# A change to a kernel

A Trainium2 kernel in raw Bass. Each change is traced through the code before it is run; then its result is given, and at the end why.

## The inputs

From the reference program:

~~~python
D_MODEL = 1024
BATCH = 1
SEQ = 256
DEPTH = 1
CONV_DIM = D_MODEL
CONV_WIDTH = 3
N_HEADS = 16
HEAD_DIM = 64
ATTN_DIM = N_HEADS * HEAD_DIM
MOBA_BLOCK = 256
TOP_BLOCKS = 3
Q_CHUNK = 32
ROPE_THETA = 10000.0
IN_PROJ_DIM = 3 * CONV_DIM + 3 * ATTN_DIM + 2 * D_MODEL
N_EXPERTS = 32
TOP_K = 4
D_FF = D_MODEL
SWIGLU_LIMIT = 7.0
SWIGLU_ALPHA = 1.702
MOE_BLOCK = 128
EPS = 1e-5
kernel_name = "hybrid_gated_conv_moba_moe_block"
_drawn_inputs = setup_inputs
def setup_inputs(seed: int = 0) -> dict:
    key = jax.random.key(seed)
    ks = jax.random.split(key, 16)
    f32 = jnp.float32
    nrm = lambda k, shape, fan_in: jax.random.normal(k, shape, f32) * (fan_in ** -0.5)
    return {
        "x": jax.random.normal(ks[0], (BATCH, SEQ, D_MODEL), f32),
        "norm_mix_g": 1.0 + 0.02 * jax.random.normal(ks[1], (D_MODEL,), f32),
        "w_in": nrm(ks[2], (D_MODEL, IN_PROJ_DIM), D_MODEL),
        "conv_w": nrm(ks[3], (CONV_WIDTH, CONV_DIM), CONV_WIDTH),
        "w_conv_out": nrm(ks[4], (CONV_DIM, D_MODEL), CONV_DIM),
        "w_attn_out": nrm(ks[5], (ATTN_DIM, D_MODEL), ATTN_DIM),
        "w_out": nrm(ks[6], (D_MODEL, D_MODEL), D_MODEL),
        "norm_ffn_g": 1.0 + 0.02 * jax.random.normal(ks[7], (D_MODEL,), f32),
        "router_w": nrm(ks[8], (D_MODEL, N_EXPERTS), D_MODEL),
        "router_b": 0.01 * jax.random.normal(ks[9], (N_EXPERTS,), f32),
        "w_gate_up": nrm(ks[10], (N_EXPERTS, D_MODEL, 2 * D_FF), D_MODEL),
        "b_gate_up": 0.02 * jax.random.normal(ks[11], (N_EXPERTS, 2 * D_FF), f32),
        "w_down": nrm(ks[12], (N_EXPERTS, D_FF, D_MODEL), D_FF),
        "b_down": 0.02 * jax.random.normal(ks[13], (N_EXPERTS, D_MODEL), f32),
        "norm_final_g": 1.0 + 0.02 * jax.random.normal(ks[14], (D_MODEL,), f32),
    }
def setup_inputs(seed=0):
    import zlib
    import numpy as np
    out = dict(_drawn_inputs(seed))
    spreads = {}
    factors = {'b_gate_up': 5.658, 'b_down': 6.434, 'norm_final_g': 2.879}
    for name, (base, spread) in spreads.items():
        noise = np.random.default_rng([zlib.crc32(name.encode()), seed]).standard_normal(out[name].shape)
        drawn = base * np.exp(spread * noise) if base else spread * noise
        out[name] = __import__('jax').numpy.asarray(drawn.astype(out[name].dtype))
    for name, factor in factors.items():
        out[name] = (out[name] * factor).astype(out[name].dtype)
    return out
~~~

## The kernel

This version passes the check below. Parts that the changes do not touch are left out, as marked.

~~~python
from contextlib import ExitStack
import numpy as np
import concourse.bass as bass
from concourse import mybir
F32 = mybir.dt.float32
F32R = mybir.dt.float32r
I32 = mybir.dt.int32
ALU = mybir.AluOpType
ACT = mybir.ActivationFunctionType
AX_X = mybir.AxisListType.X
P = 128
D = 1024
SEQ = 256
HEADS = 16
HEAD_DIM = 64
EXPERTS = 32
TOP_K = 4
D_FF = 1024
EPS = 1e-5
SWIGLU_LIMIT = 7.0
SWIGLU_ALPHA = 1.702
ROPE_THETA = 10000.0
SCALE = HEAD_DIM ** -0.5
KC = D // P
TT = SEQ // P
HALF = 512
PAIRS = HEADS // 2
COLS = 256
UNIT = KC * COLS
RING = 8
AHEAD = 2
SLOTS = 64
FIRST_SLOT = 0
PASSES = (FIRST_SLOT + SEQ + SLOTS - 1) // SLOTS
MASKED = -3.0e38
BUSY_START, BUSY_FEAT, BUSY_LAST, BUSY_STEP, BUSY_TOP, BUSY_SLOTS = 30, 8, 6, 3, 8, 4
ROUTE_STEPS = 2
GROUPS = [("q", 3 * D), ("k", 4 * D), ("v", 5 * D), ("conv_c", D), ("conv_x", 2 * D), ("conv_b", 0),
          ("gate_conv", 6 * D), ("gate_attn", 7 * D)]
PER_GROUP = D // COLS
IN_UNITS = [(g, i, c0 + i * COLS) for g, c0 in GROUPS for i in range(PER_GROUP)]
OUT_UNITS = [(g, i, i * COLS) for g in ("conv_out", "attn_out", "w_out") for i in range(PER_GROUP)]
MIX_UNITS = IN_UNITS + OUT_UNITS
N_MIX = len(MIX_UNITS)
ATTN_FROM = 3 * PER_GROUP
GU_UNITS = KC
DOWN_UNITS = KC // 2
EXPERT_UNITS = GU_UNITS + DOWN_UNITS
LATE = 6
OWN = 3
FIRST_EXPERTS = 3
PAD = -3.4e38
TAKEN = 3.4e38
BY_ACT = ("q", "k", "v", "conv_c", "gate_conv", "gate_attn")
TABLE = {}
# ... lines 56 to 60 left out
TABLE_COLS = _at
def constants():
    t = np.zeros((P, TABLE_COLS), np.float32)
    def put(name, a):
        lo, hi = TABLE[name]
        t[:, lo:hi] = a
# ... lines 67 to 71 left out
    half = HEAD_DIM // 2
# ... lines 73 to 78 left out
def build(nc, x, table, norm_mix_g, w_in, conv_w, w_conv_out, w_attn_out, w_out, norm_ffn_g, router_w,
          router_b, w_gate_up, b_gate_up, w_down, b_down, norm_final_g, out):
    with ExitStack() as ctx:
        def sb(name, shape, dt=F32):
            return ctx.enter_context(nc.sbuf_tensor(name, shape, dt))
        def sem(name):
            return ctx.enter_context(nc.semaphore(name))
        ring = sb("ring", [P, RING, UNIT])
        with ExitStack() as mixing:
            def early(name, shape):
                return mixing.enter_context(nc.sbuf_tensor(name, shape, F32R))
# ... lines 90 to 98 left out
        g_fin = sb("g_fin", [P, D])
        tab = sb("tab", [P, TABLE_COLS])
        h_tok = sb("h_tok", [P, TT, D])
        n_tok = sb("n_tok", [P, TT, D])
# ... lines 103 to 108 left out
        g_mix = sb("g_mix", [P, KC])
# ... lines 110 to 112 left out
        stat = sb("stat", [P, 8])
# ... lines 114 to 134 left out
        def tb(name, lo=0, n=None):
            a, b = TABLE[name]
            return tab[:, a + lo:(b if n is None else a + lo + n)]
# ... lines 138 to 146 left out
        n_feat = conv
        square = area_b[:, 0:D]
        def part(area, at, n):
            return area[:, at:at + n]
# ... lines 151 to 156 left out
        final = part(area_a, 0, TT * D).rearrange("p (t c) -> p t c", t=TT)
# ... lines 158 to 163 left out
        ps = ctx.enter_context(nc.psum_tensor("ps", [P, 8, HALF], F32))
        GATE, UP, Y0, Y1 = 0, 1, 2, 3
        ACT_T, SCAT_T, XG, XG_T = GATE, UP, Y0, Y1
        LOGITS, LOGITS_T, COUNTS, SPARE_BANK = 7, 0, 1, 6
        table_in = sem("table_in")
        x_in = [sem(f"x_in{t}") for t in range(TT)]
        gain_in = sem("gain_in")
        small_in = sem("small_in")
        bias_in = sem("bias_in")
        slot_in = [sem(f"slot_in{i}") for i in range(RING)]
        unit_used = sem("unit_used")
        taken_act = sem("taken_act")
        taken_dve = sem("taken_dve")
        hi_done = sem("hi_done")
        lo_dve = sem("lo_dve")
        lo_pool = sem("lo_pool")
        full_ready = sem("full_ready")
        a_hi_ready = sem("a_hi_ready")
        a_lo_ready = sem("a_lo_ready")
        a_lo_dve = sem("a_lo_dve")
        b_hi_ready = sem("b_hi_ready")
        b_lo_ready = sem("b_lo_ready")
        own_in = [sem(f"own_in{i}") for i in range(OWN)]
# ... lines 187 to 194 left out
        meaned = sem("meaned")
        rooted = sem("rooted")
        normed = sem("normed")
        flipped = sem("flipped")
        feat_ready = sem("feat_ready")
        roped = sem("roped")
        scored = sem("scored")
# ... lines 202 to 230 left out
        scattered = sem("scattered")
        summed = sem("summed")
        final_squared = sem("final_squared")
        final_meaned = sem("final_meaned")
        final_rooted = sem("final_rooted")
        final_step = sem("final_step")
        weighted = sem("weighted")
        final_ready = sem("final_ready")
        stored = sem("stored")
        block = ctx.enter_context(nc.Block())
        def wait_unit(eng, n):
            eng.wait_ge(slot_in[n % RING], 16 * (n // RING + 1))
        own = (area_d[:, 0:UNIT], q_feat[:].rearrange("p c s -> p (c s)"),
               area_c[:].rearrange("p c s -> p (c s)")[:, 0:UNIT])
        def ring_place(n):
            return ring[:, n % RING, :], slot_in[n % RING], 16 * (n // RING + 1)
        def own_place(i, loads):
            return own[i], own_in[i], 16 * loads
        def late_place(i, loads):
            return ring_late[:, i, :], late_in[i], 16 * loads
        BUFFERS = RING + OWN + LATE
        FIRST_PLACES = ([ring_place(N_MIX + i) for i in range(RING)] + [own_place(i, 1) for i in range(OWN)]
                        + [late_place(i, 1) for i in range(LATE)]
                        + [ring_place(N_MIX + RING + i) for i in range(RING)]
                        + [own_place(i, 2) for i in range(OWN)] + [late_place(i, 2) for i in range(LATE)]
                        + [ring_place(N_MIX + 2 * RING + i) for i in range(RING)])[:FIRST_EXPERTS * EXPERT_UNITS]
        def place(it, u):
            if isinstance(it, int) and it < FIRST_EXPERTS:
                return FIRST_PLACES[it * EXPERT_UNITS + u]
            buf, landed, value = FIRST_PLACES[(FIRST_EXPERTS - 1) * EXPERT_UNITS + u]
            return buf, landed, it * 16 + (value - 16 * (FIRST_EXPERTS - 1))
        def wait_expert_unit(eng, it, u):
            _, landed, value = place(it, u)
            eng.wait_ge(landed, value)
        def taken(n):
            by_act = MIX_UNITS[n][0] in BY_ACT
            count = sum((m[0] in BY_ACT) == by_act for m in MIX_UNITS[:n + 1])
            return (taken_act if by_act else taken_dve), count
        def expert_passes(eng, start, body, finish, begun=0, end=None):
            start(0)
            with eng.Fori(begun, EXPERTS) as e:
                body(0, e)
            finish(0)
            eng.wait_ge(route_step, ROUTE_STEPS)
            count = eng.value_load(most_i[0:1, 0:1], min_val=0, max_val=2 * SEQ)
            with eng.If(count > SLOTS):
                with eng.Fori(1, PASSES) as r:
                    start(r)
                    with eng.Fori(0, EXPERTS) as e:
                        body(r, e)
                    finish(r)
                if end is not None:
                    end()
        @block.sync
        def _(sp):
            mix_dram = {"conv_out": w_conv_out, "attn_out": w_attn_out, "w_out": w_out}
            def load_unit(n):
                name, _, c0 = MIX_UNITS[n]
                src = mix_dram.get(name, w_in)[:, c0:c0 + COLS].rearrange("(k p) n -> p k n", p=P)
                if n >= RING:
                    sp.wait_ge(lo_dve, n - RING + 1)
                    sp.wait_ge(lo_pool, n - RING + 1)
                sp.dma_start(ring[:, n % RING, :].rearrange("p (k n) -> p k n", k=KC), src).then_inc(
                    slot_in[n % RING], 16)
            for t in range(TT):
                sp.dma_start(h_tok[:, t, :], x[t * P:(t + 1) * P, :]).then_inc(x_in[t], 16)
            load_unit(0)
            sp.dma_start(tab[:], table).then_inc(table_in, 16)
            sp.dma_start(g_mix[:], norm_mix_g).then_inc(gain_in, 16)
            load_unit(1)
            sp.dma_start(taps[:], conv_w).then_inc(small_in, 16)
            sp.dma_start(r_w[:], router_w.rearrange("(k p) e -> p k e", p=P)).then_inc(small_in, 16)
            sp.dma_start(r_b[:], router_b.partition_broadcast(P)).then_inc(small_in, 16)
            sp.dma_start(g_ffn[:], norm_ffn_g.partition_broadcast(P)).then_inc(small_in, 16)
            for n in range(2, N_MIX):
                load_unit(n)
            def load_expert_unit(it, e, u):
                buf, landed, _ = place(it, u)
                if u < GU_UNITS:
                    src = w_gate_up[bass.ds(e, 1), u * P:(u + 1) * P, :].rearrange("e p n -> (e p) n")
                else:
                    src = w_down[bass.ds(e, 1), :, :].rearrange(
                        "e (h c p) n -> c p (e h) n", h=2, c=DOWN_UNITS)[u - GU_UNITS]
                    buf = buf.rearrange("p (h n) -> p h n", h=2)
                sp.dma_start(buf, src).then_inc(landed, 16)
            def start(r):
                if not isinstance(r, int):
                    return
                def load_first(i):
                    load_expert_unit(i // EXPERT_UNITS, i // EXPERT_UNITS, i % EXPERT_UNITS)
                sp.wait_ge(attn_taken, PAIRS)
                load_first(RING)
                sp.wait_ge(a_hi_ready, 5)
                sp.wait_ge(a_lo_ready, 3)
                load_first(RING + 1)
                for i in range(RING):
                    sp.wait_ge(lo_dve, N_MIX + i - RING + 1)
                    sp.wait_ge(lo_pool, N_MIX + i - RING + 1)
                    load_first(i)
                sp.wait_ge(b_hi_ready, 8)
                sp.wait_ge(b_lo_ready, 8)
                load_first(RING + 2)
                sp.wait_ge(unit_used, N_MIX)
                for i in range(RING + OWN, FIRST_EXPERTS * EXPERT_UNITS):
                    if i >= BUFFERS:
                        sp.wait_ge(unit_used, N_MIX + i - BUFFERS + 1)
                    load_first(i)
            def body(r, e):
                it = r * EXPERTS + e
                for u in range(EXPERT_UNITS):
                    sp.wait_ge(unit_used, it * EXPERT_UNITS + (N_MIX + u + 1 - EXPERT_UNITS))
                    load_expert_unit(it, e, u)
            def finish(r):
                for q in range(2 * TT):
                    t, n = q // 2, q % 2
                    cols = slice(n * HALF, (n + 1) * HALF)
                    sp.wait_ge(final_ready, r * (2 * TT) + (q + 1))
                    sp.dma_start(out[t * P:(t + 1) * P, cols], final[:, t, cols]).then_inc(stored, 16)
            def end():
                sp.wait_ge(stored, PASSES * 2 * TT * 16)
# ... lines 351 to 353 left out
        def _(pool):
            def lo_half(n):
                pool.wait_ge(hi_done, n + 1)
                pool.tensor_tensor(w_lo[:, n % AHEAD, UNIT // 2:], ring[:, n % RING, UNIT // 2:],
                                   w_hi[:, n % AHEAD, UNIT // 2:].bitcast(F32), ALU.subtract).then_inc(lo_pool, 1)
            pool.memset(weight_t[:], 0.0).then_inc(weight_zeroed, 1)
            pool.memset(area_a[:], 0.0).then_inc(zeroed, 1)
            pool.memset(area_c[:, :, 0:2], 0.0).then_inc(zeroed, 1)
            pool.memset(logit[:, :, EXPERTS:], PAD).then_inc(zeroed, 1)
            lo_half(0)
            for b in range(2):
                pool.wait_ge(a_hi_ready, b + 1)
                two = slice(2 * b, 2 * b + 2)
                pool.tensor_tensor(a_lo[:, two, :], n_feat[:, two, :], a_hi[:, two, :].bitcast(F32),
                                   ALU.subtract).then_inc(a_lo_ready, 1)
            lo_half(1)
            for n in range(N_MIX):
                name, i, _ = MIX_UNITS[n]
                if n == N_MIX - PER_GROUP:
                    pool.wait_ge(unit_used, n)
                    pool.memset(b_gu[:], 0.0).then_inc(bias_zeroed, 1)
                    pool.memset(b_dn[:], 0.0).then_inc(bias_zeroed, 1)
                    pool.wait_ge(bias_zeroed, 2)
                    pool.dma_start(b_gu[0:EXPERTS, :], b_gate_up).then_inc(bias_in, 16)
                    pool.dma_start(b_dn[0:EXPERTS, :], b_down).then_inc(bias_in, 16)
                    pool.dma_start(g_fin[:], norm_final_g.partition_broadcast(P)).then_inc(bias_in, 16)
                if n == N_MIX - 1:
                    pool.wait_ge(*taken(n - PER_GROUP))
                    pool.memset(y_sb[:, 0, :], 0.0).then_inc(y0_ready, 1)
                    pool.memset(y_sb[:, 1, :], 0.0).then_inc(y1_ready, 1)
                    pool.memset(scat_sb, 0.0).then_inc(scat_ready, 1)
                if n + AHEAD < N_MIX:
                    lo_half(n + AHEAD)
                if name == "conv_b":
                    pool.wait_ge(b_hi_ready, i + 1)
                    two = slice(2 * i, 2 * i + 2)
                    pool.tensor_tensor(b_lo[:, two, :], conv[:, two, :], b_hi[:, two, :].bitcast(F32),
                                       ALU.subtract).then_inc(b_lo_ready, 1)
                if n == len(IN_UNITS) - 1:
                    pool.wait_ge(a_hi_ready, 5)
                    pool.tensor_tensor(a_lo[:], q_feat[:], a_hi[:].bitcast(F32), ALU.subtract).then_inc(a_lo_ready, 1)
        @block.tensor
        def _(pe):
            def keep_busy(count, operand=tb("ident")):
                for _ in range(count):
                    pe.matmul(ps[:, SPARE_BANK, 0:P], operand, operand, start=True, stop=True)
            def flip(i):
                for c in range(2 * i, 2 * i + 2):
                    for t in range(TT):
                        at = (c % 2) * SEQ + t * P
                        mm = pe.transpose(ps[:, 2 + c // 2, at:at + P], n_tok[:, t, c * P:(c + 1) * P], tb("ident"))
                mm.then_inc(flipped, 1)
            def part_logits(i):
                pe.wait_ge(feat_ready, i + 1)
                for k in range(2 * i, 2 * i + 2):
                    rows = slice((k % 4) * EXPERTS, (k % 4 + 1) * EXPERTS)
                    mm = pe.matmul(ps[rows, LOGITS, 0:SEQ], r_w[:, k, :], n_feat[:, k, :], start=(k < 4),
                                   stop=(k >= 4), skip_group_check=True)
                return mm
            def project(n):
                name, i, _ = MIX_UNITS[n]
                bank = n % 2
                w_parts = [w[:, n % AHEAD, :].rearrange("p (k n) -> p k n", k=KC) for w in (w_hi, w_lo)]
                x_parts = (b_hi, b_lo) if name in ("conv_out", "w_out") else (a_hi, a_lo)
                pe.wait_ge(lo_dve, n + 1)
                pe.wait_ge(lo_pool, n + 1)
                if n >= 2:
                    pe.wait_ge(*taken(n - 2))
                for m in range(2):
                    for k in range(KC):
                        if name == "w_out" and i == 0 and m == 0 and k % 2 == 0:
                            pe.wait_ge(b_lo_ready, 5 + k // 2)
                        if n == 0 and m == 0 and k % 2 == 0:
                            pe.wait_ge(*((a_lo_ready, k // 2 + 1) if k < KC // 2 else (a_lo_dve, k // 2 - 1)))
                        for wp, xp in ((0, 0), (0, 1), (1, 0)):
                            w, src = w_parts[wp], x_parts[xp]
                            if name in ("v", "w_out"):
                                left_op, right_op = src[:, k, m * P:(m + 1) * P], w[:, k, :]
                            else:
                                left_op, right_op = w[:, k, m * P:(m + 1) * P], src[:, k, :]
                            mm = pe.matmul(ps[:, bank, m * COLS:(m + 1) * COLS], left_op, right_op,
                                           start=(k == 0 and wp + xp == 0), stop=(k == KC - 1 and wp == 1))
                mm.then_inc(unit_used, 1)
            def score(j):
                pe.wait_ge(roped, PER_GROUP + j // 2 + 1)
                if j >= 1:
                    pe.wait_ge(exp_done, j)
                pe.matmul(ps[:, 2, 0:SEQ].rearrange("p (h s) -> p h s", h=2), q_feat[:, j, 0:P],
                          k_feat[:, j, :, 0:P], start=True, stop=True)
                mm = pe.matmul(ps[:, 3, :].rearrange("p (h s) -> p h s", h=2), q_feat[:, j, P:SEQ],
                               k_feat[:, j, :, :], start=True, stop=True)
                mm.then_inc(scored, 1)
            def flip_prob(j):
                pe.wait_ge(prob_ready, j + 1)
                if j >= 1:
                    pe.wait_ge(prob_t_ready, j)
                for h in range(2):
                    for b in range(3):
                        mm = pe.transpose(ps[:, 4 + h, b * P:(b + 1) * P], prob[:, h, b * P:(b + 1) * P],
                                          tb("ident"))
                mm.then_inc(prob_flipped, 1)
            def attend(j):
                pe.wait_ge(prob_t_ready, j + 1)
                if j == 0:
                    pe.wait_ge(*taken(ATTN_FROM - 1))
                else:
                    pe.wait_ge(attn_taken, j)
                for kt in range(2):
                    for h in range(2):
                        v = n_tok[:, kt, j * P + h * HEAD_DIM:j * P + (h + 1) * HEAD_DIM]
                        lo = kt * P
                        mm = pe.matmul(ps[h * HEAD_DIM:(h + 1) * HEAD_DIM, 6, lo:SEQ], v,
                                       prob_t[:, h, 2 * lo:2 * lo + SEQ - lo], start=(kt == 0), stop=(kt == 1),
                                       skip_group_check=True)
                mm.then_inc(attended, 1)
            pe.wait_ge(weight_zeroed, 1)
            keep_busy(BUSY_START, weight_t[:, 0:P])
            pe.wait_ge(table_in, 16)
            pe.wait_ge(normed, 1)
            for i in range(4):
                flip(i)
            keep_busy(BUSY_FEAT)
            for n in range(N_MIX):
                if MIX_UNITS[n][0] == "attn_out" and MIX_UNITS[n][1] == 0:
                    pe.wait_ge(a_lo_ready, 3)
                if MIX_UNITS[n][0] == "conv_out" and MIX_UNITS[n][1] == 0:
                    pe.wait_ge(b_lo_ready, 4)
                project(n)
                if n == N_MIX - 1:
# ... lines 483 to 493 left out
                    flip_prob(s - 1)
                if 2 <= s < PAIRS + 2:
                    attend(s - 2)
            keep_busy(BUSY_LAST)
            part_logits(2)
            pe.wait_ge(hg_ready, 4)
            flip(3)
# ... lines 501 to 518 left out
            def flip_weights():
                pe.wait_ge(weighted, 1)
                for t in range(TT):
                    mm = pe.transpose(ps[0:EXPERTS, XG, t * P:(t + 1) * P], weight[:, t, :], tb("ident"))
                    if t == 0:
                        mm.then_inc(scat_flipped, 1)
                mm.then_inc(routed, 1)
            def start_result():
                pe.wait_ge(logit_step, 3)
                for t in range(TT):
                    for n in range(2):
                        pe.matmul(ps[:, 4 + 2 * t + n, :], weight_t[:, t * P:(t + 1) * P],
                                  b_dn[:, n * HALF:(n + 1) * HALF], start=True, stop=True)
            def gather(g, busy):
                pe.wait_ge(onehot_ready, g)
                pe.wait_ge(y0_ready, busy)
                for t in range(TT):
                    for n in range(2):
                        mm = pe.matmul(ps[n * SLOTS:(n + 1) * SLOTS, XG, :], onehot[:, t, :],
                                       n_tok[:, t, n * HALF:(n + 1) * HALF], start=(t == 0), stop=(t == TT - 1),
                                       skip_group_check=True)
                mm.then_inc(gathered, 1)
            def flip_gathered(g, busy):
                if isinstance(g, int) and g == 1:
                    keep_busy(BUSY_STEP)
                pe.wait_ge(xg_ready, g)
                pe.wait_ge(y1_ready, busy)
                for c in range(4):
                    mm = pe.transpose(ps[:, XG_T, c * P:(c + 1) * P], xg_sb[:, c * P:(c + 1) * P], tb("ident"))
                mm.then_inc(xg_flipped, 1)
            def scatter(t, n, restart=False):
                return pe.matmul(ps[:, 4 + 2 * t + n, :], scat_sb[:, t, :], y_sb[:, n, :],
                                 start=restart, stop=True, skip_group_check=True)
# ... lines 552 to 619 left out
            def scatter_waits(n):
                pe.wait_ge(y0_ready, n)
                pe.wait_ge(y1_ready, n)
                pe.wait_ge(scat_ready, n)
            def finish(r):
                scatter_waits((r + 1) * EXPERTS + 1)
                for t in range(TT):
                    for n in range(2):
                        scatter(t, n).then_inc(scattered, 1)
            expert_passes(pe, start, body, finish, begun=FIRST_EXPERTS - 1)
        @block.scalar
        def _(act):
            def load_root_table():
                act.wait_ge(ones_ready, 1)
                act.activation(spare[:, 1:2], spare[:, 0:1], ACT.Sqrt)
            def squares(t):
                act.activation(square, h_tok[:, t, :], ACT.Square,
                               accum_out=stat[:, t:t + 1]).then_inc(squared, 1)
            def hi(n):
                wait_unit(act, n)
                if n >= AHEAD:
                    act.wait_ge(unit_used, n - AHEAD + 1)
                act.copy(w_hi[:, n % AHEAD, :], ring[:, n % RING, :]).then_inc(hi_done, 1)
            def root(n):
                act.wait_ge(meaned, n)
                act.activation(stat[:, 4:4 + TT], stat[:, 2:2 + TT], ACT.Sqrt).then_inc(rooted, 1)
# ... lines 646 to 676 left out
            def take_prob_t(j):
                act.wait_ge(prob_flipped, j + 1)
                if j >= 1:
                    act.wait_ge(attended, j)
                act.copy(prob_t, ps[:, 4:6, 0:3 * P]).then_inc(prob_t_ready, 1)
            load_root_table()
            act.wait_ge(x_in[0], 16)
            squares(0)
            root(1)
            hi(0)
            for b in range(4):
                act.wait_ge(full_ready, b + 1)
                act.copy(a_hi[:, 2 * b:2 * b + 2, :], n_feat[:, 2 * b:2 * b + 2, :]).then_inc(a_hi_ready, 1)
            hi(1)
            for n in range(N_MIX):
                name, i, _ = MIX_UNITS[n]
# ... lines 693 to 700 left out
                if n == len(IN_UNITS) - 1:
                    act.wait_ge(attn_taken, PAIRS)
                    act.copy(a_hi[:], q_feat[:]).then_inc(a_hi_ready, 1)
                    load_root_table()
                if name == "attn_out":
                    act.wait_ge(*taken(n))
                    act.copy(b_hi[:, two, :], merged[:, two, :]).then_inc(b_hi_ready, 1)
                if name == "w_out" and i >= 1:
                    act.wait_ge(flipped, 4 + i)
                    act.copy(n_feat[:, 2 * i - 2:2 * i, :].rearrange("p c s -> p (c s)"),
                             ps[:, 1 + i, :]).then_inc(feat_ready, 1)
                if name == "w_out":
# ... lines 713 to 754 left out
            def finish(r):
                load_root_table()
                for t in range(TT):
                    for n in range(2):
                        act.wait_ge(summed, r * (2 * TT) + (2 * t + n + 1))
                        cols = slice(n * HALF, (n + 1) * HALF)
                        act.activation(final[:, t, cols], h_tok[:, t, cols], ACT.Square,
                                       accum_out=half_sum[:, t, n:n + 1]).then_inc(final_squared, 1)
                    act.wait_ge(final_meaned, r * TT + (t + 1))
                    act.activation(stat[:, 4 + t:5 + t], stat[:, 2 + t:3 + t], ACT.Sqrt).then_inc(final_rooted, 1)
            expert_passes(act, start, body, finish)
        @block.vector
        def _(dve):
            done = [0]
            def link(ins):
                done[0] += 1
                ins.then_inc(dve_done, 1)
                dve.wait_ge(dve_done, done[0])
            def mean(src):
                dve.tensor_scalar(stat[:, 2:2 + TT], src, 1.0 / D, EPS, ALU.mult, ALU.add).then_inc(meaned, 1)
            def lo_half(n):
                dve.wait_ge(hi_done, n + 1)
                dve.tensor_tensor(w_lo[:, n % AHEAD, 0:UNIT // 2], ring[:, n % RING, 0:UNIT // 2],
                                  w_hi[:, n % AHEAD, 0:UNIT // 2].bitcast(F32), ALU.subtract).then_inc(lo_dve, 1)
            def inv_root(n, to):
                dve.wait_ge(rooted, n)
                link(dve.reciprocal(to, stat[:, 4:4 + TT]))
            def pairs(n):
                return ps[:, n % 2, :].rearrange("p (m s) -> p m s", m=2)
# ... lines 784 to 843 left out
            def normalise(j):
                dve.wait_ge(exp_done, j + 1)
                link(dve.reciprocal(row_inv[:], row_sum[:]))
                for q in range(2):
                    for h in range(2):
                        i = 2 * q + h
                        lo, hi = (0, P) if q == 0 else (P, 3 * P)
                        last = dve.tensor_scalar(prob[:, h, lo:hi], prob[:, h, lo:hi], row_inv[:, i:i + 1], None,
                                                 ALU.mult)
                last.then_inc(prob_ready, 1)
            def take_attn(j):
                dve.wait_ge(attended, j + 1)
                dve.tensor_copy(q_feat[:, j, :], ps[:, 6, 0:SEQ]).then_inc(attn_taken, 1)
# ... lines 857 to 866 left out
            last.then_inc(normed, 1)
            lo_half(0)
            dve.wait_ge(gain_in, 16)
            dve.wait_ge(flipped, 4)
            for c in range(KC):
                last = dve.tensor_scalar(n_feat[:, c, :], ps[:, 2 + c // 2, (c % 2) * SEQ:(c % 2 + 1) * SEQ],
                                         g_mix[:, c:c + 1], None, ALU.mult)
                if c % 2:
                    last.then_inc(full_ready, 1)
            for b in range(2, 4):
                dve.wait_ge(a_hi_ready, b + 1)
                two = slice(2 * b, 2 * b + 2)
                dve.tensor_tensor(a_lo[:, two, :], n_feat[:, two, :], a_hi[:, two, :].bitcast(F32),
                                  ALU.subtract).then_inc(a_lo_dve, 1)
            lo_half(1)
            dve.wait_ge(zeroed, 2)
            dve.wait_ge(small_in, 16 * 4)
            for n in range(N_MIX):
                name, i, _ = MIX_UNITS[n]
                s = n - ATTN_FROM
# ... lines 887 to 902 left out
                if name == "attn_out":
                    two = slice(2 * i, 2 * i + 2)
                    dve.wait_ge(b_hi_ready, 5 + i)
                    dve.tensor_tensor(b_lo[:, two, :], merged[:, two, :], b_hi[:, two, :].bitcast(F32),
                                      ALU.subtract).then_inc(b_lo_ready, 1)
                if 0 <= s < PAIRS:
                    normalise(s)
                if 2 <= s < PAIRS + 2:
                    take_attn(s - 2)
            dve.wait_ge(flipped, 8)
            dve.wait_ge(feat_ready, 3)
            dve.tensor_copy(n_feat[:, KC - 2:, :].rearrange("p c s -> p (c s)"), ps[:, 5, :]).then_inc(feat_ready, 1)
            dve.wait_ge(squared, 1 + TT * PER_GROUP)
            link(dve.tensor_reduce(stat[:, 0:TT], part_sum[:], AX_X, ALU.add))
# ... lines 917 to 941 left out
            def count_most():
                dve.wait_ge(routed, 4)
                link(dve.tensor_reduce(most[:], ps[:, LOGITS, 0:EXPERTS], AX_X, ALU.max))
                dve.tensor_scalar(most_i[:], most[:], float(FIRST_SLOT), None, ALU.add).then_inc(route_step, 1)
                dve.wait_ge(route_step, ROUTE_STEPS)
            def weigh():
                shape = [P, TT, EXPERTS]
                dve.wait_ge(logit_step, 2)
                link(dve.tensor_tensor(weight[:], weight[:], chosen[:], ALU.mult))
                link(dve.tensor_reduce(top[:], weight[:], AX_X, ALU.add))
                link(dve.reciprocal(first[:], top[:]))
                dve.tensor_tensor(weight[:], weight[:], first[:].unsqueeze(2).to_broadcast(shape),
                                  ALU.mult).then_inc(weighted, 1)
                dve.wait_ge(weighted, 1)
            def next_tokens(e):
                for t in range(TT):
                    last = dve.tensor_scalar(onehot[:, t, :], tb("slot", 0, SLOTS), slot_of[:, t, bass.ds(e, 1)],
                                             inv_h[:, t:t + 1], ALU.is_equal, ALU.mult)
                last.then_inc(onehot_ready, 1)
            def pick_bias(e):
                dve.tensor_copy(pick, tab[:, bass.ds(e + TABLE["ident"][0], 1)].to_broadcast([P, SLOTS])).then_inc(
                    pick_ready, 1)
# ... lines 964 to 976 left out
            def body(r, e):
# ... lines 978 to 993 left out
                dve.scalar_tensor_tensor(out=up_sb, in0=up_sb, scalar=1.0, in1=gate_sb, op0=ALU.add,
                                         op1=ALU.mult).then_inc(up_ready, 1)
                dve.wait_ge(up_ready, it * 2 + 2)
                dve.wait_ge(sig_ready, it + 1)
                dve.tensor_tensor(act_sb, up_sb, sig_sb, ALU.mult).then_inc(act_ready, 1)
                dve.wait_ge(unit_used, it * EXPERT_UNITS + (N_MIX + EXPERT_UNITS))
                dve.tensor_copy(y_sb[:, 1, :], ps[:, Y1, :]).then_inc(y1_ready, 1)
            def finish(r):
                def add(t):
                    for n in range(2):
                        cols = slice(n * HALF, (n + 1) * HALF)
                        dve.wait_ge(scattered, r * (2 * TT) + (2 * t + n + 1))
                        dve.tensor_tensor(h_tok[:, t, cols], h_tok[:, t, cols], ps[:, 4 + 2 * t + n, :],
                                          ALU.add).then_inc(summed, 1)
                def final_mean(t):
                    dve.wait_ge(final_squared, r * (2 * TT) + 2 * (t + 1))
                    dve.tensor_tensor(stat[:, t:t + 1], half_sum[:, t, 0:1], half_sum[:, t, 1:2],
                                      ALU.add).then_inc(final_step, 1)
                    dve.wait_ge(final_step, r * (2 * TT) + (2 * t + 1))
                    dve.tensor_scalar(stat[:, 2 + t:3 + t], stat[:, t:t + 1], 1.0 / D, EPS, ALU.mult,
                                      ALU.add).then_inc(final_meaned, 1)
                def final_norm(t):
                    dve.wait_ge(final_rooted, r * TT + (t + 1))
                    dve.reciprocal(stat[:, 6 + t:7 + t], stat[:, 4 + t:5 + t]).then_inc(final_step, 1)
                    dve.wait_ge(final_step, r * (2 * TT) + (2 * t + 2))
                    for n in range(2):
                        cols = slice(n * HALF, (n + 1) * HALF)
                        dve.scalar_tensor_tensor(out=final[:, t, cols], in0=h_tok[:, t, cols],
                                                 scalar=stat[:, 6 + t:7 + t], in1=g_fin[:, cols], op0=ALU.mult,
                                                 op1=ALU.mult).then_inc(final_ready, 1)
                for t in range(TT):
                    add(t)
                dve.wait_ge(summed, (r + 1) * (2 * TT))
                for t in range(TT):
                    final_mean(t)
                    final_norm(t)
            expert_passes(dve, start, body, finish)
def kernel(**inputs):
    import concourse.bacc as bacc
    from concourse.bass_utils import run_bass_kernel_spmd
    a = {n: np.ascontiguousarray(v) for n, v in inputs.items()}
    arrays = {
        "x": a["x"].reshape(SEQ, D),
        "table": constants(),
        "norm_mix_g": np.ascontiguousarray(a["norm_mix_g"].reshape(KC, P).T),
        "w_in": a["w_in"],
        "conv_w": np.ascontiguousarray(a["conv_w"].reshape(3, KC, P).transpose(2, 1, 0)),
        "w_conv_out": a["w_conv_out"],
        "w_attn_out": a["w_attn_out"],
        "w_out": a["w_out"],
        "norm_ffn_g": a["norm_ffn_g"],
        "router_w": a["router_w"],
        "router_b": a["router_b"],
        "w_gate_up": a["w_gate_up"],
        "b_gate_up": a["b_gate_up"],
        "w_down": a["w_down"],
        "b_down": a["b_down"],
        "norm_final_g": a["norm_final_g"],
    }
    nc = bacc.Bacc("TRN2", target_bir_lowering=False, num_devices=1)
    args = [nc.dram_tensor(f"in_{n}", v.shape, mybir.dt.from_np(v.dtype), kind="ExternalInput").ap()
            for n, v in arrays.items()]
    args.append(nc.dram_tensor("out_hidden", (SEQ, D), F32, kind="ExternalOutput").ap())
    build(nc, *args)
    r = run_bass_kernel_spmd(nc, [{f"in_{n}": v for n, v in arrays.items()}], core_ids=[0])
    return r.results[0]["out_hidden"].reshape(1, SEQ, D)
~~~

## The check

Each version is built for the chip and then run in the instruction-level simulator with its race detector on. The run must end, and the outputs must be finite and agree with the reference within bounds. A version can fail by a data race, a semaphore race, a deadlock, NaN or inf, wrong values, a read of memory that it has not written, or a refusal by the build. The simulator fills memory that was never written with NaN and refuses most reads of bytes that still belong to an earlier tile.

## Change 1, to the kernel above

~~~diff
--- before.py
+++ after.py
@@ -47,8 +47,9 @@
 DOWN_UNITS = KC // 2
 EXPERT_UNITS = GU_UNITS + DOWN_UNITS
 LATE = 6
+LATE_ORDER = (0, 2, 1, 3, 4, 5)
 OWN = 3
-FIRST_EXPERTS = 3
+FIRST_EXPERTS = 4
 PAD = -3.4e38
 TAKEN = 3.4e38
 BY_ACT = ("q", "k", "v", "conv_c", "gate_conv", "gate_attn")
@@ -165,6 +166,7 @@
         GATE, UP, Y0, Y1 = 0, 1, 2, 3
         ACT_T, SCAT_T, XG, XG_T = GATE, UP, Y0, Y1
         LOGITS, LOGITS_T, COUNTS, SPARE_BANK = 7, 0, 1, 6
+        ident_in = sem("ident_in")
         table_in = sem("table_in")
         x_in = [sem(f"x_in{t}") for t in range(TT)]
         gain_in = sem("gain_in")
@@ -177,10 +179,10 @@
         hi_done = sem("hi_done")
         lo_dve = sem("lo_dve")
         lo_pool = sem("lo_pool")
-        full_ready = sem("full_ready")
+        hi_first = sem("hi_first")
         a_hi_ready = sem("a_hi_ready")
+        x_lo_ready = sem("x_lo_ready")
         a_lo_ready = sem("a_lo_ready")
-        a_lo_dve = sem("a_lo_dve")
         b_hi_ready = sem("b_hi_ready")
         b_lo_ready = sem("b_lo_ready")
         own_in = [sem(f"own_in{i}") for i in range(OWN)]
@@ -233,11 +235,14 @@
         final_squared = sem("final_squared")
         final_meaned = sem("final_meaned")
         final_rooted = sem("final_rooted")
+        final_summed = sem("final_summed")
         final_step = sem("final_step")
         weighted = sem("weighted")
         final_ready = sem("final_ready")
         stored = sem("stored")
         block = ctx.enter_context(nc.Block())
+        def x_flipped(c):
+            return ps[:, 2 + c // 2, (c % 2) * SEQ:(c % 2 + 1) * SEQ]
         def wait_unit(eng, n):
             eng.wait_ge(slot_in[n % RING], 16 * (n // RING + 1))
         own = (area_d[:, 0:UNIT], q_feat[:].rearrange("p c s -> p (c s)"),
@@ -249,11 +254,14 @@
         def late_place(i, loads):
             return ring_late[:, i, :], late_in[i], 16 * loads
         BUFFERS = RING + OWN + LATE
-        FIRST_PLACES = ([ring_place(N_MIX + i) for i in range(RING)] + [own_place(i, 1) for i in range(OWN)]
-                        + [late_place(i, 1) for i in range(LATE)]
-                        + [ring_place(N_MIX + RING + i) for i in range(RING)]
-                        + [own_place(i, 2) for i in range(OWN)] + [late_place(i, 2) for i in range(LATE)]
-                        + [ring_place(N_MIX + 2 * RING + i) for i in range(RING)])[:FIRST_EXPERTS * EXPERT_UNITS]
+        def first_place(i):
+            turn, at = divmod(i, BUFFERS)
+            if at < RING:
+                return ring_place(N_MIX + turn * RING + at)
+            if at < RING + OWN:
+                return own_place(at - RING, turn + 1)
+            return late_place(LATE_ORDER[at - RING - OWN], turn + 1)
+        FIRST_PLACES = [first_place(i) for i in range(FIRST_EXPERTS * EXPERT_UNITS)]
         def place(it, u):
             if isinstance(it, int) and it < FIRST_EXPERTS:
                 return FIRST_PLACES[it * EXPERT_UNITS + u]
@@ -294,9 +302,10 @@
                     slot_in[n % RING], 16)
             for t in range(TT):
                 sp.dma_start(h_tok[:, t, :], x[t * P:(t + 1) * P, :]).then_inc(x_in[t], 16)
+            sp.dma_start(tb("ident"), table[:, 0:P]).then_inc(ident_in, 16)
+            sp.dma_start(g_mix[:], norm_mix_g).then_inc(gain_in, 16)
             load_unit(0)
-            sp.dma_start(tab[:], table).then_inc(table_in, 16)
-            sp.dma_start(g_mix[:], norm_mix_g).then_inc(gain_in, 16)
+            sp.dma_start(tab[:, P:], table[:, P:]).then_inc(table_in, 16)
             load_unit(1)
             sp.dma_start(taps[:], conv_w).then_inc(small_in, 16)
             sp.dma_start(r_w[:], router_w.rearrange("(k p) e -> p k e", p=P)).then_inc(small_in, 16)
@@ -320,8 +329,8 @@
                     load_expert_unit(i // EXPERT_UNITS, i // EXPERT_UNITS, i % EXPERT_UNITS)
                 sp.wait_ge(attn_taken, PAIRS)
                 load_first(RING)
-                sp.wait_ge(a_hi_ready, 5)
-                sp.wait_ge(a_lo_ready, 3)
+                sp.wait_ge(a_hi_ready, KC + 1)
+                sp.wait_ge(a_lo_ready, 1)
                 load_first(RING + 1)
                 for i in range(RING):
                     sp.wait_ge(lo_dve, N_MIX + i - RING + 1)
@@ -330,8 +339,9 @@
                 sp.wait_ge(b_hi_ready, 8)
                 sp.wait_ge(b_lo_ready, 8)
                 load_first(RING + 2)
-                sp.wait_ge(unit_used, N_MIX)
                 for i in range(RING + OWN, FIRST_EXPERTS * EXPERT_UNITS):
+                    if i < BUFFERS:
+                        sp.wait_ge(unit_used, N_MIX - 1 if i < RING + OWN + 2 else N_MIX)
                     if i >= BUFFERS:
                         sp.wait_ge(unit_used, N_MIX + i - BUFFERS + 1)
                     load_first(i)
@@ -361,11 +371,6 @@
             pool.memset(area_c[:, :, 0:2], 0.0).then_inc(zeroed, 1)
             pool.memset(logit[:, :, EXPERTS:], PAD).then_inc(zeroed, 1)
             lo_half(0)
-            for b in range(2):
-                pool.wait_ge(a_hi_ready, b + 1)
-                two = slice(2 * b, 2 * b + 2)
-                pool.tensor_tensor(a_lo[:, two, :], n_feat[:, two, :], a_hi[:, two, :].bitcast(F32),
-                                   ALU.subtract).then_inc(a_lo_ready, 1)
             lo_half(1)
             for n in range(N_MIX):
                 name, i, _ = MIX_UNITS[n]
@@ -390,7 +395,7 @@
                     pool.tensor_tensor(b_lo[:, two, :], conv[:, two, :], b_hi[:, two, :].bitcast(F32),
                                        ALU.subtract).then_inc(b_lo_ready, 1)
                 if n == len(IN_UNITS) - 1:
-                    pool.wait_ge(a_hi_ready, 5)
+                    pool.wait_ge(a_hi_ready, KC + 1)
                     pool.tensor_tensor(a_lo[:], q_feat[:], a_hi[:].bitcast(F32), ALU.subtract).then_inc(a_lo_ready, 1)
         @block.tensor
         def _(pe):
@@ -416,15 +421,18 @@
                 w_parts = [w[:, n % AHEAD, :].rearrange("p (k n) -> p k n", k=KC) for w in (w_hi, w_lo)]
                 x_parts = (b_hi, b_lo) if name in ("conv_out", "w_out") else (a_hi, a_lo)
                 pe.wait_ge(lo_dve, n + 1)
-                pe.wait_ge(lo_pool, n + 1)
+                if n >= 1:
+                    pe.wait_ge(lo_pool, n + 1)
                 if n >= 2:
                     pe.wait_ge(*taken(n - 2))
-                for m in range(2):
-                    for k in range(KC):
-                        if name == "w_out" and i == 0 and m == 0 and k % 2 == 0:
-                            pe.wait_ge(b_lo_ready, 5 + k // 2)
-                        if n == 0 and m == 0 and k % 2 == 0:
-                            pe.wait_ge(*((a_lo_ready, k // 2 + 1) if k < KC // 2 else (a_lo_dve, k // 2 - 1)))
+                for k in range(KC):
+                    if name == "w_out" and i == 0 and k % 2 == 0:
+                        pe.wait_ge(b_lo_ready, 5 + k // 2)
+                    if n == 0:
+                        pe.wait_ge(x_lo_ready, k + 1)
+                        if k == KC // 2:
+                            pe.wait_ge(lo_pool, 1)
+                    for m in range(2):
                         for wp, xp in ((0, 0), (0, 1), (1, 0)):
                             w, src = w_parts[wp], x_parts[xp]
                             if name in ("v", "w_out"):
@@ -432,7 +440,8 @@
                             else:
                                 left_op, right_op = w[:, k, m * P:(m + 1) * P], src[:, k, :]
                             mm = pe.matmul(ps[:, bank, m * COLS:(m + 1) * COLS], left_op, right_op,
-                                           start=(k == 0 and wp + xp == 0), stop=(k == KC - 1 and wp == 1))
+                                           start=(k == 0 and wp + xp == 0), stop=(k == KC - 1 and wp == 1),
+                                           skip_group_check=True)
                 mm.then_inc(unit_used, 1)
             def score(j):
                 pe.wait_ge(roped, PER_GROUP + j // 2 + 1)
@@ -468,14 +477,14 @@
                 mm.then_inc(attended, 1)
             pe.wait_ge(weight_zeroed, 1)
             keep_busy(BUSY_START, weight_t[:, 0:P])
-            pe.wait_ge(table_in, 16)
+            pe.wait_ge(ident_in, 16)
             pe.wait_ge(normed, 1)
             for i in range(4):
                 flip(i)
             keep_busy(BUSY_FEAT)
             for n in range(N_MIX):
                 if MIX_UNITS[n][0] == "attn_out" and MIX_UNITS[n][1] == 0:
-                    pe.wait_ge(a_lo_ready, 3)
+                    pe.wait_ge(a_lo_ready, 1)
                 if MIX_UNITS[n][0] == "conv_out" and MIX_UNITS[n][1] == 0:
                     pe.wait_ge(b_lo_ready, 4)
                 project(n)
@@ -494,6 +503,7 @@
                     flip_prob(s - 1)
                 if 2 <= s < PAIRS + 2:
                     attend(s - 2)
+            pe.wait_ge(table_in, 16)
             keep_busy(BUSY_LAST)
             part_logits(2)
             pe.wait_ge(hg_ready, 4)
@@ -683,10 +693,15 @@
             act.wait_ge(x_in[0], 16)
             squares(0)
             root(1)
-            hi(0)
-            for b in range(4):
-                act.wait_ge(full_ready, b + 1)
-                act.copy(a_hi[:, 2 * b:2 * b + 2, :], n_feat[:, 2 * b:2 * b + 2, :]).then_inc(a_hi_ready, 1)
+            act.wait_ge(gain_in, 16)
+            for half in range(2):
+                wait_unit(act, 0)
+                cols = slice(half * (UNIT // 2), (half + 1) * (UNIT // 2))
+                act.copy(w_hi[:, 0, cols], ring[:, 0, cols]).then_inc(hi_first if half == 0 else hi_done, 1)
+                for c in range(half * (KC // 2), (half + 1) * (KC // 2)):
+                    act.wait_ge(flipped, c // 2 + 1)
+                    act.activation(a_hi[:, c, :], x_flipped(c), ACT.Copy,
+                                   scale=g_mix[:, c:c + 1]).then_inc(a_hi_ready, 1)
             hi(1)
             for n in range(N_MIX):
                 name, i, _ = MIX_UNITS[n]
@@ -773,7 +788,7 @@
             def mean(src):
                 dve.tensor_scalar(stat[:, 2:2 + TT], src, 1.0 / D, EPS, ALU.mult, ALU.add).then_inc(meaned, 1)
             def lo_half(n):
-                dve.wait_ge(hi_done, n + 1)
+                dve.wait_ge(*((hi_first, 1) if n == 0 else (hi_done, n + 1)))
                 dve.tensor_tensor(w_lo[:, n % AHEAD, 0:UNIT // 2], ring[:, n % RING, 0:UNIT // 2],
                                   w_hi[:, n % AHEAD, 0:UNIT // 2].bitcast(F32), ALU.subtract).then_inc(lo_dve, 1)
             def inv_root(n, to):
@@ -867,19 +882,14 @@
             last.then_inc(normed, 1)
             lo_half(0)
             dve.wait_ge(gain_in, 16)
-            dve.wait_ge(flipped, 4)
             for c in range(KC):
-                last = dve.tensor_scalar(n_feat[:, c, :], ps[:, 2 + c // 2, (c % 2) * SEQ:(c % 2 + 1) * SEQ],
-                                         g_mix[:, c:c + 1], None, ALU.mult)
-                if c % 2:
-                    last.then_inc(full_ready, 1)
-            for b in range(2, 4):
-                dve.wait_ge(a_hi_ready, b + 1)
-                two = slice(2 * b, 2 * b + 2)
-                dve.tensor_tensor(a_lo[:, two, :], n_feat[:, two, :], a_hi[:, two, :].bitcast(F32),
-                                  ALU.subtract).then_inc(a_lo_dve, 1)
+                dve.wait_ge(a_hi_ready, c + 1)
+                dve.scalar_tensor_tensor(out=a_lo[:, c, :], in0=x_flipped(c), scalar=g_mix[:, c:c + 1],
+                                         in1=a_hi[:, c, :].bitcast(F32), op0=ALU.mult,
+                                         op1=ALU.subtract).then_inc(x_lo_ready, 1)
             lo_half(1)
             dve.wait_ge(zeroed, 2)
+            dve.wait_ge(table_in, 16)
             dve.wait_ge(small_in, 16 * 4)
             for n in range(N_MIX):
                 name, i, _ = MIX_UNITS[n]
@@ -999,34 +1009,40 @@
                 dve.wait_ge(unit_used, it * EXPERT_UNITS + (N_MIX + EXPERT_UNITS))
                 dve.tensor_copy(y_sb[:, 1, :], ps[:, Y1, :]).then_inc(y1_ready, 1)
             def finish(r):
-                def add(t):
-                    for n in range(2):
-                        cols = slice(n * HALF, (n + 1) * HALF)
-                        dve.wait_ge(scattered, r * (2 * TT) + (2 * t + n + 1))
-                        dve.tensor_tensor(h_tok[:, t, cols], h_tok[:, t, cols], ps[:, 4 + 2 * t + n, :],
-                                          ALU.add).then_inc(summed, 1)
+                def add(t, n):
+                    cols = slice(n * HALF, (n + 1) * HALF)
+                    dve.wait_ge(scattered, r * (2 * TT) + (2 * t + n + 1))
+                    dve.tensor_tensor(h_tok[:, t, cols], h_tok[:, t, cols], ps[:, 4 + 2 * t + n, :],
+                                      ALU.add).then_inc(summed, 1)
                 def final_mean(t):
                     dve.wait_ge(final_squared, r * (2 * TT) + 2 * (t + 1))
                     dve.tensor_tensor(stat[:, t:t + 1], half_sum[:, t, 0:1], half_sum[:, t, 1:2],
-                                      ALU.add).then_inc(final_step, 1)
-                    dve.wait_ge(final_step, r * (2 * TT) + (2 * t + 1))
+                                      ALU.add).then_inc(final_summed, 1)
+                    dve.wait_ge(final_summed, r * TT + (t + 1))
                     dve.tensor_scalar(stat[:, 2 + t:3 + t], stat[:, t:t + 1], 1.0 / D, EPS, ALU.mult,
                                       ALU.add).then_inc(final_meaned, 1)
-                def final_norm(t):
+                def final_root(t):
                     dve.wait_ge(final_rooted, r * TT + (t + 1))
                     dve.reciprocal(stat[:, 6 + t:7 + t], stat[:, 4 + t:5 + t]).then_inc(final_step, 1)
-                    dve.wait_ge(final_step, r * (2 * TT) + (2 * t + 2))
-                    for n in range(2):
-                        cols = slice(n * HALF, (n + 1) * HALF)
-                        dve.scalar_tensor_tensor(out=final[:, t, cols], in0=h_tok[:, t, cols],
-                                                 scalar=stat[:, 6 + t:7 + t], in1=g_fin[:, cols], op0=ALU.mult,
-                                                 op1=ALU.mult).then_inc(final_ready, 1)
-                for t in range(TT):
-                    add(t)
+                    dve.wait_ge(final_step, r * TT + (t + 1))
+                def final_norm(t, n):
+                    cols = slice(n * HALF, (n + 1) * HALF)
+                    dve.scalar_tensor_tensor(out=final[:, t, cols], in0=h_tok[:, t, cols],
+                                             scalar=stat[:, 6 + t:7 + t], in1=g_fin[:, cols], op0=ALU.mult,
+                                             op1=ALU.mult).then_inc(final_ready, 1)
+                add(0, 0)
+                add(0, 1)
+                add(1, 0)
+                final_mean(0)
+                add(1, 1)
                 dve.wait_ge(summed, (r + 1) * (2 * TT))
-                for t in range(TT):
-                    final_mean(t)
-                    final_norm(t)
+                final_root(0)
+                final_norm(0, 0)
+                final_mean(1)
+                final_norm(0, 1)
+                final_root(1)
+                final_norm(1, 0)
+                final_norm(1, 1)
             expert_passes(dve, start, body, finish)
 def kernel(**inputs):
     import concourse.bacc as bacc
~~~

### Trace

1. The diff in order, without judgement.
 - `LATE_ORDER` is new and `FIRST_EXPERTS` goes from 3 to 4.
 - Semaphores `ident_in`, `hi_first`, `x_lo_ready`, `final_summed` are added; `full_ready`, `a_lo_dve` are dropped.
 - `x_flipped(c)` names PSUM banks 2 to 5.
 - `FIRST_PLACES` comes from `first_place(i)`.
 - SP loads `ident` first, then the rest of `tab`. The `q_feat` waits become `a_hi_ready` KC+1 and `a_lo_ready` 1. Two late buffers load at `unit_used` N_MIX-1.
 - Pool loses its two early `a_lo` blocks.
 - `project` swaps its `m` and `k` loops and adds `skip_group_check=True`; its waits for unit 0 change.
 - PE waits on `ident_in` early and `table_in` late.
 - ACT writes `a_hi` from PSUM and splits `hi(0)` into halves.
 - DVE writes `a_lo` from PSUM and waits on `table_in`.
 - DVE's `finish` is reordered.

2. Places. N_MIX = 32 + 12 = 44, BUFFERS = 17, EXPERT_UNITS = 12, so 48 first loads. i = 0 gives ring n = 44, slot 4, value 16*6 = 96; slot 4 had five mix loads, so this is the sixth. i = 17 gives n = 52, slot 4, value 112. i = 36 gives turn 2, at 2, n = 62, slot 6, value 128. i = 47 gives at 13, late buffer LATE_ORDER[2] = 1, value 48. For it = 4, `it * 16 + (value - 48)` adds 16 to the value at it = 3, which is the next load. SP's body waits for 48+44+u+1-12 = 81+u, which is unit (3,u) used. The counts agree. SP's `expert_passes` call and PE's `start` are left out.

3. Are late buffers 0 and 2 free at `unit_used` 43? Unit 43 reads `w_hi[:, 1]`, `w_lo[:, 1]`, `b_hi`, `b_lo`. Buffers of 8 KiB numbered 0 and 2 fit the `[:, 0]` halves of two 16 KiB tensors, but the allocation lines are left out. The printed lines show no conflict. The other late loads still wait for 44.

4. Table and gains. `tb("ident")` is filled from `table[:, 0:P]`, which presumes that ident occupies columns 0 to 127; its placement is left out. PE's flips wait on `ident_in`. DVE reaches the other columns after its own `dve.wait_ge(table_in, 16)`, and PE waits before `keep_busy(BUSY_LAST)`. ACT and DVE both wait on `gain_in` before reading `g_mix`.

5. Unit 0's weights. ACT copies columns 0 to 1023 and increments `hi_first`; DVE's `lo_half(0)` reads just those. The second copy raises `hi_done` to 1, on which Pool's `lo_half(0)` waits for columns 1024 to 2047. PE's k = 0 to 3 use columns below 1024, behind `lo_dve` 1; k = 4 waits `lo_pool` 1. `hi(1)` raises `hi_done` to 2, as both `lo_half(1)` expect. No cycle exists: the flips wait only on `weight_zeroed`, `normed` and `ident_in`, and `normed` precedes DVE's wait on `hi_first`.

6. Unit 0's activations. `flip(i)` fills bank 2+i and raises `flipped` to i+1; ACT's c waits `c // 2 + 1`, which is that bank. ACT raises `a_hi_ready` to c+1, DVE subtracts, and `x_lo_ready` k+1 admits PE to k. The DVE instruction has one PSUM tensor, one SBUF tensor and a pointer scalar, so it keeps to one PSUM input. Later counts: `a_hi_ready` reaches 9 with the `q_feat` copy, equal to KC+1; `a_lo_ready` now has one increment, and every printed waiter asks for 1.

7. Do ACT and DVE meet in a bank? After c = 0, DVE reads bank 2 columns 0 to 255 while ACT may read columns 256 to 511 of the same bank for c = 1; nothing orders them. Neither writes and the columns differ, so no data is at stake between them. The Trainium skill's PSUM page says that such read pairs do collide on the chip. Whether the simulator's detector reports a read against a read is not established, so this stays a possible fault.

8. What does the loop swap in `project` do to accumulation? The matmul writes `ps[:, bank, m * COLS:(m + 1) * COLS]`, so m = 0 holds bytes 0 to 1023 and m = 1 bytes 1024 to 2047 of the same 2 KiB bank, on all 128 partitions. The flag is `start=(k == 0 and wp + xp == 0)`, with no mention of m. By hand for n = 0, bank 0:
 - k = 0, m = 0, (0,0): start, bits cleared over the bank, columns 0 to 255 overwritten and their bits set. (0,1) and (1,0) add.
 - k = 0, m = 1, (0,0): start again. The Trainium skill's PSUM page states that a first matmul clears the written-bits of the whole bank over the quadrants it writes, not the data. The bits of columns 0 to 255 are cleared. Columns 256 to 511 then accumulate three products.
 - k = 1, m = 0, (0,0): no start, bits clear on columns 0 to 255, so it overwrites. The k = 0 sum of m = 0 is lost. (0,1) and (1,0) then add.
 - k = 2 to 7: no further start, so both halves accumulate.

 The m = 0 half ends with k = 1 to 7, the m = 1 half with k = 0 to 7.

9. Does anything close that? Formerly m was outer, so m = 0 had finished all 24 matmuls before m = 1 cleared the bits, and cleared bits leave the data alone. Now both groups are open together. `skip_group_check=True` only silences a check on groups; it does not alter the flags. No memset or other bank separates the halves. The page adds that no error is raised. All 44 units go through this path, on either bank parity, on every schedule.

10. Size of the effect. One eighth of the contraction, 128 of 1024 features, is missing from half of each unit. For q, k and the conv groups that is half of the output features; for `v` and `w_out`, m selects tokens, so tokens 0 to 127 suffer. The values stay finite: partial sums of ordinary data, then sigmoids, softmax and norms. Router choices may move too. An error of roughly a third in those entries cannot hide within a comparison bound.

11. DVE's `finish`. `add(0,0)`, `add(0,1)`, `add(1,0)` raise `summed` to 3; ACT needs 2 for `final_squared` 2, so `final_mean(0)` proceeds. `add(1,1)` gives 4, ACT squares tile 1, `final_root(0)` waits `final_rooted` 1 and `final_step` 1, and `final_mean(1)` waits `final_summed` 2. `final_norm(0, n)` overwrites ACT's squares only after `final_rooted`. The stores see `final_ready` in the order q = 0 to 3.

12. Ranking. The cleared bits of step 8 are certain on every run, and the simulator follows those bits. The shared-bank reads of step 7 are only a possible report. Late buffers and the ident columns rest on omitted lines that the printed ones do not contradict. The forecast is a run that ends with finite but wrong outputs.

Verdict before the run: it gives wrong values (chance of passing: 8 in 100).

### Result

The version failed with a data race.

~~~text
PsumBankConflict: PSUM bank conflict (core 0): DVE READ(ps) and the earlier Activation READ(ps) both use PSUM bank 2, partitions 0-31, and nothing orders them: the earlier instruction is Activation instruction #6 and engine DVE is only synchronized with Activation instructions through #5.
Prior Instruction I-3809 : ACT Activation wait:S[flipped]>=1 out=[dt.float32r@a_hi_set+256:[[2048, 128], [1, 256]]] in=[dt.float32@ps_set+1280:[[4096, 128], [1, 256]], 0, dt.float32@g_mix_set+1:[[8, 128], [1, 1]], 0] func=ActivationFunctionType.Copy  update:S[a_hi_ready]++1
Current Instruction I-4312 : DVE TensorScalarPtr wait:S[a_hi_ready]>=1 out=[dt.float32r@a_lo_set:[[2048, 128], [1, 256]]] in=[dt.float32@ps_set+1024:[[4096, 128], [1, 256]], dt.float32@g_mix_set:[[8, 128], [1, 1]], dt.float32@a_hi_set:[[2048, 128], [1, 256]]] op0=AluOpType.mult reverse0=False op1=AluOpType.subtract reverse1=False apply_transpose=False is_tensor_scalar_addr=False is_scalar_tensor_tensor=True is_tensor_tensor_scan=False negate_second_output=False  update:S[x_lo_ready]++1
~~~

## Trying a fix

Step 7 found it: Activation #6 reads bank 2 at ps_set+1280 while DVE, released by `a_hi_ready` 1, reads ps_set+1024. DVE must wait until ACT finishes both chunks of the bank. Step 8's second `start` is mended too, by clearing bits only at m = 0.

~~~diff
--- before.py
+++ after.py
@@ -441,5 +441,6 @@
                                 left_op, right_op = w[:, k, m * P:(m + 1) * P], src[:, k, :]
                             mm = pe.matmul(ps[:, bank, m * COLS:(m + 1) * COLS], left_op, right_op,
-                                           start=(k == 0 and wp + xp == 0), stop=(k == KC - 1 and wp == 1),
+                                           start=(k == 0 and m == 0 and wp + xp == 0),
+                                           stop=(k == KC - 1 and wp == 1),
                                            skip_group_check=True)
                 mm.then_inc(unit_used, 1)
@@ -884,5 +885,5 @@
             dve.wait_ge(gain_in, 16)
             for c in range(KC):
-                dve.wait_ge(a_hi_ready, c + 1)
+                dve.wait_ge(a_hi_ready, 2 * (c // 2) + 2)
                 dve.scalar_tensor_tensor(out=a_lo[:, c, :], in0=x_flipped(c), scalar=g_mix[:, c:c + 1],
                                          in1=a_hi[:, c, :].bitcast(F32), op0=ALU.mult,
~~~

DVE now waits for counts 2, 2, 4, 4, 6, 6, 8, 8, so ACT has left each bank before DVE enters, and ACT waits for no DVE subtraction, so no cycle forms. The single start clears the whole bank; the m = 1 columns overwrite first and then add. The remaining risk lies in omitted lines: the places of the late buffers and of ident, and unseen readers of the table. Chance of passing: 84 in 100.

The patched version passed the check.

The pass confirms that reading each bank only after ACT has left it clears the reported conflict; the patched version was not run on a chip. The patch cures the fault and gives up DVE's subtraction of an even chunk alongside ACT's read of the next one. "DVE must wait" is one order that serves this layout, with both engines reading the chunks from PSUM. A bank per chunk would take all eight banks, while unit 0 accumulates in bank 0 and `keep_busy` writes bank 6. No run tested the `start` hunk alone, so its need rests on step 8.

## Why change 1 failed

The Trainium skill's PSUM page keeps two engines apart by bank and quadrant, two reads at disjoint columns included. A chip would be harmed too whenever the reads overlap: the page measures ACT and DVE reads raising `PSUM_COLLISION` and mostly returning wrong data (this kernel on a chip: not run). Formerly only DVE read these flipped chunks from PSUM; ACT copied `n_feat` in SBUF after `full_ready`.

The trace in hindsight. Step 7 reached the exact pair and then played it down: "Neither writes and the columns differ, so no data is at stake between them." The PSUM page says the contrary: colliding readers mostly get wrong data, also at disjoint columns. The step left open whether the detector reports two reads; the message shows that it does.

Step 12 therefore misranked: "only a possible report" was an unordered pair at the very start of unit 0, ahead of any final comparison.

Steps 8 and 9 name a second fault by the page's bit rule, though the failing run ended before any values were compared, and step 10's size is an estimate. The patched version does not have it: `start=(k == 0 and m == 0 and wp + xp == 0)` starts only the first matmul in the bank, so m = 1 finds its bits cleared and overwrites.

To carry over. When a change makes a second engine read PSUM directly, check each pair of accesses by two engines by bank and quadrant, not by address, and require an order, separate banks or separate quadrants even when neither engine writes.
